# A change to a kernel

A Trainium2 kernel in Tile for eight cores. Each change is traced through the code before it is run; then its result is given, and at the end why.

## The inputs

From the reference program:

~~~python
D_MODEL = 1024
BATCH = 1
SEQ = 512
DEPTH = 1
N_FOURIER_GROUPS = 4
FOURIER_GROUP_DIM = 128
FOURIER_WIDTH = N_FOURIER_GROUPS * FOURIER_GROUP_DIM
DIL_PATTERNS = ((128, 1), (512, 4), (2048, 16))
N_DIL_GROUPS = 3
HEADS_PER_DIL_GROUP = 4
DIL_HEAD_DIM = 64
DIL_HEADS = N_DIL_GROUPS * HEADS_PER_DIL_GROUP
DIL_WIDTH = DIL_HEADS * DIL_HEAD_DIM
DIL_OUT_WIDTH = HEADS_PER_DIL_GROUP * DIL_HEAD_DIM
MEM_LEN = 256
MEM_HEADS = 4
MEM_HEAD_DIM = 128
MEM_WIDTH = MEM_HEADS * MEM_HEAD_DIM
N_BRANCHES = 3
COL_A_END = FOURIER_WIDTH
COL_B_END = COL_A_END + 3 * DIL_WIDTH
COL_C_END = COL_B_END + MEM_WIDTH
COL_TOTAL = COL_C_END + N_BRANCHES * D_MODEL
REL_BUCKETS = 32
REL_MAX_DIST = 1024
PEER_HEADS = 8
PEER_KEYS = 128
PEER_EXPERTS = PEER_KEYS * PEER_KEYS
PEER_QUERY_DIM = 128
PEER_HALF = PEER_QUERY_DIM // 2
PEER_TOPK = 16
PEER_CHUNK = 128
ALPHA = (2.0 * DEPTH) ** 0.25
BETA = (8.0 * DEPTH) ** -0.25
LN_EPS = 1e-5
NEG_INF = -1e30
_drawn_inputs = setup_float32
def setup_float32(seed: int = 0) -> dict:
    key = jax.random.key(0)
    ks = jax.random.split(key, 24)
    f32 = jnp.float32
    def nrm(k, shape, scale):
        return jax.random.normal(k, shape, f32) * scale
    return {
        "x": nrm(ks[0], (BATCH, SEQ, D_MODEL), 1.0),
        "mem": nrm(ks[1], (BATCH, MEM_LEN, D_MODEL), 1.0),
        "rel_bias": nrm(ks[2], (REL_BUCKETS, DIL_HEADS), 0.5),
        "ln0_g": 1.0 + nrm(ks[3], (D_MODEL,), 0.02),
        "ln0_b": nrm(ks[4], (D_MODEL,), 0.02),
        "w_in": nrm(ks[5], (DEPTH, D_MODEL, COL_TOTAL), D_MODEL ** -0.5),
        "b_in": nrm(ks[6], (DEPTH, COL_TOTAL), 0.02),
        "w_a": nrm(ks[7], (DEPTH, FOURIER_WIDTH, D_MODEL), FOURIER_WIDTH ** -0.5),
        "w_b": nrm(ks[8], (DEPTH, DIL_OUT_WIDTH, D_MODEL), DIL_OUT_WIDTH ** -0.5),
        "w_c": nrm(ks[9], (DEPTH, MEM_WIDTH, D_MODEL), MEM_WIDTH ** -0.5),
        "w_mem_kv": nrm(ks[10], (DEPTH, D_MODEL, 2 * MEM_WIDTH), D_MODEL ** -0.5),
        "w_o": nrm(ks[11], (DEPTH, D_MODEL, D_MODEL), BETA * D_MODEL ** -0.5),
        "ln1_g": 1.0 + nrm(ks[12], (DEPTH, D_MODEL), 0.02),
        "ln1_b": nrm(ks[13], (DEPTH, D_MODEL), 0.02),
        "w_pq": nrm(ks[14], (DEPTH, D_MODEL, PEER_HEADS * PEER_QUERY_DIM), D_MODEL ** -0.5),
        "sub_keys1": nrm(ks[15], (DEPTH, PEER_KEYS, PEER_HALF), PEER_HALF ** -0.5),
        "sub_keys2": nrm(ks[16], (DEPTH, PEER_KEYS, PEER_HALF), PEER_HALF ** -0.5),
        "u_tab": nrm(ks[17], (DEPTH, PEER_EXPERTS, D_MODEL), D_MODEL ** -0.5),
        "v_tab": nrm(ks[18], (DEPTH, PEER_EXPERTS, D_MODEL), BETA),
        "ln2_g": 1.0 + nrm(ks[19], (DEPTH, D_MODEL), 0.02),
        "ln2_b": nrm(ks[20], (DEPTH, D_MODEL), 0.02),
    }
def setup_float32(seed=0):
    import zlib
    import numpy as np
    out = dict(_drawn_inputs(seed))
    spreads = {}
    factors = {'b_in': 3.191, 'ln2_g': 2.836, 'ln2_b': 2.949}
    for name, (base, spread) in spreads.items():
        noise = np.random.default_rng([zlib.crc32(name.encode()), seed]).standard_normal(out[name].shape)
        drawn = base * np.exp(spread * noise) if base else spread * noise
        out[name] = __import__('jax').numpy.asarray(drawn.astype(out[name].dtype))
    for name, factor in factors.items():
        out[name] = (out[name] * factor).astype(out[name].dtype)
    return out
def setup_inputs():
    return {k: jnp.asarray(v).astype(jnp.bfloat16) for k, v in setup_float32(0).items()}
~~~

## The kernel

This version passes the check below. Parts that the changes do not touch are left out, as marked.

~~~python
import math
import numpy as np
import ml_dtypes
import concourse.bass as bass
import concourse.tile as tile
from concourse import mybir, masks
BF = mybir.dt.bfloat16
F32 = mybir.dt.float32
U32 = mybir.dt.uint32
AF = mybir.ActivationFunctionType
ALU = mybir.AluOpType
AX = mybir.AxisListType
P = 128
ALPHA = 2.0 ** 0.25
EPS = 1e-5
# ... lines 16 to 19 left out
def _bucket(rel):
    half, max_exact = 16, 8
# ... lines 22 to 49 left out
def _dft_seq():
# ... lines 51 to 53 left out
    for h in range(2):
        cols = tok[h * 256:(h + 1) * 256]
# ... lines 56 to 71 left out
def kernel(tc, ins, outs):
    nc = tc.nc
    out = outs[0]
    PE, DVE, ACT, POOL, SP = nc.tensor, nc.vector, nc.scalar, nc.gpsimd, nc.sync
    ohd = nc.inline_tensor(_onehot_table(), name="ohtab")
    dftd = nc.inline_tensor(_dft_seq(), name="dftseq")
    cbd = nc.inline_tensor(_const_bf(), name="constbf")
    x = ins["x"][0, :, :]
    w_in = ins["w_in"][0, :, :]
    b_in = ins["b_in"][0, :]
    pid = nc.partition_id()
    half = pid // 4
    u = pid % 4
    from contextlib import ExitStack
    es = ExitStack()
    with es:
        per = es.enter_context(tc.sbuf_pool(name="per", bufs=1))
        big = es.enter_context(tc.sbuf_pool(name="big", bufs=1))
        mid_cm = tc.sbuf_pool(name="mid", bufs=1, side="right")
        mid = mid_cm.__enter__()
        ps = es.enter_context(tc.psum_pool(name="ps", bufs=1))
# ... lines 93 to 98 stand in the diff
            return mm([P, 1024], BF, "tp", 2)
        def a2a(outap, inap, **kw):
            with tc.collective(replica_groups=GROUPS, shared_outs=[outap], sems=1) as cc:
                (recv,) = cc.sems
                inc = cc.remote_dma_broadcast_einops(outap, inap, remote_sem=recv, **kw)
# ... lines 104 to 168 stand in the diff
        def hankel(start, m):
            v = flat[bass.ds(start, m * 256)].rearrange("(t c) -> t c", c=256)[:, 0:P]
            v = v.unsqueeze(0).to_broadcast([P, m, P])
            pairs = [list(e) for e in v.ap]
            pairs[0] = [1, P]
            return bass.AP(v.tensor, v.offset, pairs)
# ... lines 175 to 192 stand in the diff
        wc = mid.tile([P, 4, 1024], BF, name="wc")
# ... lines 194 to 277 stand in the diff
            for kk in range(4):
                for m in range(2):
                    k = k2 * 4 + kk
                    PE.transpose(tp[:, kk * 256 + m * P:kk * 256 + (m + 1) * P], memt[:, m, k * P:(k + 1) * P], ident)
            ACT.copy(memT[:, k2 * 4:(k2 + 1) * 4, :].rearrange("p k c -> p (k c)"), tp[:])
# ... lines 283 to 306 left out
        def scoreB(l):
            sc = mm([P, 1024], F32, "sc", 1)
# ... lines 309 to 316 left out
            DVE.tensor_reduce(out=nm[:], in_=sc[:, 0:768], axis=AX.X, op=ALU.max, negate=True)
            pe = early.tile([P, 768], BF, name="pe", bufs=2)
            den = early.tile([P, 1], F32, name="den", bufs=2)
            ACT.activation(pe[:], sc[:, 0:768], AF.Exp, bias=nm[:], accum_out=den[:])
            rd = early.tile([P, 1], F32, name="rd", bufs=2)
# ... lines 322 to 355 stand in the diff
            cl = slice(l * P, (l + 1) * P)
            PE.matmul(scc[:, 0:256], qcT[:, cl], KcT[:, :], start=True, stop=True)
            nm = early.tile([P, 1], F32, name="nmc", bufs=2)
            DVE.tensor_reduce(out=nm[:], in_=scc[:, 0:256], axis=AX.X, op=ALU.max, negate=True)
# ... lines 360 to 369 left out
        gsend = early.tile([P, 8, 3, 64], BF, name="gsend")
        def gate(b):
            pz = proj(lambda k: wG[:, k, b, :], full, 128, 512)
            ACT.activation(gsend[:, :, b, :], pz[:].rearrange("p (s t) -> p s t", s=8), AF.Tanh, bias=bGh[:, b:b + 1], scale=0.5)
# ... lines 374 to 379 left out
        def pvB(l):
            tp = tpt()
            for m in range(6):
                PE.transpose(tp[:, m * P:(m + 1) * P], peB[l][:, m * P:(m + 1) * P], ident)
            pT = early.tile([P, 6, P], BF, name="pT", bufs=2)
            DVE.tensor_copy(out=pT[:].rearrange("p m c -> p (m c)"), in_=tp[:, 0:768])
            return pT
        def pvB2(l, pT):
            po = mm()
            for m in range(6):
                vv = V0[:, m, :] if m < 4 else V12[:, l, m - 4, :]
                PE.matmul(po[0:64, 0:P], vv, pT[:, m, :], start=(m == 0), stop=(m == 5))
            for hh in range(2):
                DVE.tensor_copy(out=osend[0:64, hh * 4 + l * 2:hh * 4 + l * 2 + 2, 2, :], in_=po[0:64, 0:P].rearrange("p (a t) -> p a t", a=2))
        def pvC(l):
            tp = tpt()
# ... lines 396 to 398 left out
            ACT.copy(pT[:].rearrange("p m c -> p (m c)"), tp[:, 0:256])
            return pT
        def pvC2(l, pT):
            po = mm()
            for m in range(2):
                PE.matmul(po[:, 0:P], Vc[:, m, :], pT[:, m, :], start=(m == 0), stop=(m == 1))
# ... lines 405 to 429 stand in the diff
        rso = early.tile([P, 1], F32, name="rso")
        rstd(rso[0:64, :], mvo[0:64, 1:2], 64)
        xor = early.tile([64, 1024], F32, name="xor")
        DVE.tensor_scalar(xor[:], xo[:], mvo[0:64, 0:1], rso[0:64, :], ALU.subtract, ALU.mult)
        pxo = mm()
        for k in range(8):
            PE.transpose(pxo[:, k * 64:(k + 1) * 64], xor[:, k * P:(k + 1) * P], identf[0:64, 0:64])
        xresT = per.tile([P, 8, 64], F32, name="xresT")
        ga0 = early.tile([P, 16], F32, name="ga0")
# ... lines 439 to 444 stand in the diff
            for k in range(8):
                PE.transpose(tp[:, k * P:(k + 1) * P], uraws[i][:, k * P:(k + 1) * P], ident)
            if i % 2 == 0:
# ... lines 448 to 462 stand in the diff
        oselb = per.tile([P, 2, 64], BF, name="oselb")
        ov = orecv[:].rearrange("p (h u) f -> p h u f", h=2)
        DVE.tensor_copy(out=osel[:].rearrange("p u b t -> p u (b t)"), in_=ov[:, bass.ds(half, 1), :, 0:128].rearrange("p h u f -> p (h u) f"))
        ovb = orecv[0:64, :, 128:192].rearrange("p (h u e) f -> p h u e f", h=2, e=2)
        for e in range(2):
            DVE.tensor_copy(out=oselb[e * 64:(e + 1) * 64, :, :], in_=ovb[:, bass.ds(half, 1), :, e, :].rearrange("p h u f -> p (h u) f"))
        msum = []
        gv = grecv[:].rearrange("p r (b t) -> p r b t", b=3)
        for b, w in enumerate((wa, wc, wb)):
            nu = 4 if b < 2 else 2
            py = mm()
# ... lines 474 to 479 left out
            msum.append(mb)
# ... lines 481 to 483 left out
        DVE.tensor_add(mT[:], msum[0][:], msum[2][:])
        pmo = mm()
# ... lines 486 to 493 stand in the diff
            return ap.unsqueeze(2).to_broadcast([P, 8, n])
        xs2 = late.tile([P, 2, 8, 64], F32, name="xs2", tag="k4")
        DVE.scalar_tensor_tensor(out=xs2[:, 0, :, :], in0=pmo[:].rearrange("p (k t) -> p k t", k=8), scalar=0.5, in1=xresT[:], op0=ALU.mult, op1=ALU.add)
        ACT.activation(xs2[:, 1, :, :], xs2[:, 0, :, :], AF.Square)
        pst = mm([P, 1024], F32, "sc", 1)
# ... lines 499 to 501 left out
        x1 = xs2[:, 0, :, :]
        mean = pst[:, 0:64]
        msq = late.tile([P, 64], F32, name="msq")
        ACT.activation(msq[:], mean, AF.Square)
        DVE.tensor_tensor(out=x1, in0=x1, in1=bk(mean, 64), op=ALU.subtract)
# ... lines 507 to 517 stand in the diff
        h1f = late.tile([P, 8, 512], BF, name="h1f")
        a2a(h1f[:], hhl[:, 0, :, :].rearrange("p k t -> p (k t)"), repeat="R p f -> S p R f")
        resf = late.tile([P, 8, 64], F32, name="resf", tag="g2", bufs=8)
        POOL.tensor_scalar_mul(resf[:], h1T[:], ALPHA)
        reshl = late.tile([P, 2, 8, 64], BF, name="reshl")
        POOL.tensor_copy(out=reshl[:, 0, :, :], in_=resf[:])
# ... lines 524 to 531 stand in the diff
                for k in range(8):
                    PE.matmul(pq[:, h * 64:(h + 1) * 64], wpq[:, k, h * P:(h + 1) * P], hhl[:, j, k, :], start=(j == 0 and k == 0), stop=(j == 1 and k == 7))
        qhi = late.tile([P, 512], BF, name="qhi")
        ACT.copy(qhi[:], pq[:])
        qlo = late.tile([P, 512], BF, name="qlo")
        DVE.tensor_tensor(out=qlo[:], in0=pq[:], in1=qhi[:], op=ALU.subtract)
# ... lines 538 to 549 left out
        late2 = es.enter_context(tc.sbuf_pool(name="late2", bufs=1, side="right", reuse_waits="tile"))
        Vt = late.tile([P, 16, 1024], BF, name="Vt")
        vr = ins["v_tab"][0, :, :].rearrange("(i j) d -> j i d", j=P)
        for i in range(4):
            SP.dma_start(out=Vt[:, i * 4:(i + 1) * 4, :], in_=vr[:, i * 4:(i + 1) * 4, :])
        act = late.tile([P, 16, 8, 64], BF, name="act")
        h1v = h1f[:].rearrange("p r (k t) -> p r k t", k=8)
        def ux(i):
            pu = mm()
# ... lines 559 to 565 stand in the diff
        for hh in range(4):
            for s in range(2):
# ... lines 568 to 570 left out
                DVE.match_replace(out=wk[:], in_to_replace=vals[:, hh, s, 0:8], in_values=sv, imm_value=-3e38)
# ... lines 572 to 580 stand in the diff
        ic = late.tile([P, 4, 16], U32, name="ic")
        for hh in range(4):
            cv = cand[:, hh, :]
# ... lines 584 to 588 left out
            DVE.max_index(out=ic[:, hh, 8:16], in_max=top[:, hh, 8:16], in_values=wk[:])
# ... lines 590 to 599 stand in the diff
        DVE.tensor_single_scalar(ab[:, 0, :], dec[:, 2, :], 5, ALU.logical_shift_right)
# ... lines 601 to 618 stand in the diff
            for hg in range(2):
                hs = slice(hg * 64, (hg + 1) * 64)
                PE.transpose(tp[hs, f * 64:(f + 1) * 64], lists[hs, f, :], ident[hs, hs])
        DVE.tensor_copy(out=lT[:].rearrange("p f t -> p (f t)"), in_=tp[:, 0:192])
        grs = [late2.tile([P, 8, 16, 16], BF, name="gr%d" % q) for q in range(4)]
        ohs = {}
        def onehots(q):
            ts = slice(q * 16, (q + 1) * 16)
            ohB = late2.tile([P, P, 16], BF, name="ohB", bufs=2)
            DVE.tensor_tensor(out=ohB[:], in0=iota16[:], in1=lT[:, 1, ts].unsqueeze(1).to_broadcast([P, P, 16]), op=ALU.is_equal)
            ohA = late2.tile([P, P, 16], BF, name="ohA", bufs=2)
            DVE.tensor_tensor(out=ohA[:], in0=iota16[:], in1=lT[:, 0, ts].unsqueeze(1).to_broadcast([P, P, 16]), op=ALU.is_equal)
            DVE.tensor_tensor(out=ohA[:], in0=ohA[:], in1=lT[:, 2, ts].unsqueeze(1).to_broadcast([P, P, 16]), op=ALU.mult)
            ohs[q] = (ohB, ohA)
        def gmat(q):
            ohB, ohA = ohs[q]
            gs = late2.tile([P, 8, 16, 16], BF, name="gs", bufs=2)
            for t4 in range(4):
                gp = mm()
                for tt in range(4):
                    t = t4 * 4 + tt
                    PE.matmul(gp[:, tt * P:(tt + 1) * P], ohB[:, :, t], ohA[:, :, t], start=True, stop=True)
                o = gs[:].rearrange("p s i t -> p t (s i)")[:, t4 * 4:(t4 + 1) * 4, :]
                ACT.copy(o, gp[:].rearrange("p (t e) -> p t e", t=4))
            a2a(grs[q][:].rearrange("p r i t -> p r (i t)"), gs[:].rearrange("p r i t -> p r (i t)"), rearrange="R p S f -> S p R f")
        gas = {}
        def gamul(q):
            gas[q] = late2.tile([P, 16, 8, 16], BF, name="ga", bufs=2)
            DVE.tensor_tensor(out=gas[q][:], in0=act[:, :, :, q * 16:(q + 1) * 16], in1=grs[q][:].rearrange("p r i t -> p i r t"), op=ALU.mult)
        onehots(0)
        gmat(0)
        ux(11)
        ux(12)
# ... lines 652 to 678 stand in the diff
        reds = {}
        def reduce1(q):
            pr = mm([P, 1024], F32, "sc", 1)
            acc = pr[:, 0:128]
# ... lines 683 to 692 left out
        def reduce2(q):
            pr, x2, xr2 = reds[q]
            st = pr[:, 512:544]
            PE.matmul(st, onesf[:, :], xr2[:].rearrange("p s t -> p (s t)"), start=True, stop=True)
            x2c = x2[:, 0, :, :]
            msq = late.tile([P, 16], F32, name="msq2", bufs=2)
            ACT.activation(msq[:], st[:, 0:16], AF.Square)
            DVE.tensor_tensor(out=x2c, in0=x2c, in1=bk(st[:, 0:16], 16), op=ALU.subtract)
# ... lines 701 to 719 stand in the diff
        def outp(q):
            for r in range(4):
                for a in range(2):
# ... lines 723 to 739 stand in the diff
        ogather(3)
        outp(3)
~~~

## The check

Each version is built for the chip and then run in the instruction-level simulator with its race detector on. The run must end, and the outputs must be finite and agree with the reference within bounds. A version can fail by a data race, a semaphore race, a deadlock, NaN or inf, wrong values, a read of memory that it has not written, or a refusal by the build. The simulator fills memory that was never written with NaN and refuses most reads of bytes that still belong to an earlier tile. Tile gives a tile its slot at its first write; tiles of one tag take their slots in the order in which the code first writes them, while other ready work may be reordered; a deadlock over slots is found when the kernel is built. The race detector takes semaphore waits and drains, with what follows from them, as order. Queue order serves between TensorE's matmuls and transposes, except in the row-tile case below; on another engine it does not order a compute instruction's write after an earlier compute instruction's read, whatever the distance. It also counts as data races, when nothing orders them, two engines on one PSUM bank and 32-partition quadrant, reads included; two matmuls from different row tiles of one tiling mode into one bank and quadrant; and two Pool instructions in which different Q7 cores both read or both write the same 16 partitions, the cores being counted from each operand's start partition. A wait on an engine's compute instruction covers its earlier compute instructions. Most reads of SBUF or PSUM bytes last written under another tensor's name are refused, padding included.

## Change 1, to the kernel above

~~~diff
--- before.py
+++ after.py
@@ -93,6 +93,7 @@
         dram = es.enter_context(tc.tile_pool(name="dram", bufs=1, space=bass.MemoryType.DRAM))
         early_cm = tc.sbuf_pool(name="early", bufs=1)
         early = early_cm.__enter__()
+        es.enter_context(tc.manual_schedule())
         def mm(shape=(P, 512), dt=F32, name="mm", bufs=4):
             return ps.tile(list(shape), dt, name=name, tag=name, bufs=bufs)
         def tpt():
@@ -104,65 +105,122 @@
                 cc.wait_inc(recv, inc, acquire=[outap])
         xr = x.rearrange("(i r) d -> r i d", r=4)
         xt = [early.tile([P, 1024], BF, name="xt%d" % r) for r in range(4)]
-        for r in range(2):
+        for r in range(4):
             SP.dma_start(out=xt[r][:], in_=xr[r, :, :])
         cb = per.tile([P, 640], BF, name="cb")
-        SP.dma_start(out=cb[:], in_=cbd[:, :])
-        for r in range(2, 4):
-            SP.dma_start(out=xt[r][:], in_=xr[r, :, :])
+        oht = early.tile([33, 9 * 256], BF, name="oht", tag="s1")
+        ACT.dma_start(out=cb[:], in_=cbd[:, :])
+        ACT.dma_start(out=oht[:], in_=ohd[:, :])
         ident = cb[:, 0:128]
         iota = cb[:, 128:256]
         dc = cb[:, 256:512]
         anti = cb[:, 512:640]
-        rw = early.tile([64, P], BF, name="rw")
+        rw = early.tile([32, P], BF, name="rw")
+        rw2 = early.tile([32, P], BF, name="rw2")
         relb = early.tile([33, 3], BF, name="relb")
+        mhalf = per.tile([P, 1], F32, name="mhalf")
+        ones1 = per.tile([1, P], BF, name="ones1")
+        onesf = per.tile([P, P], F32, name="onesf")
+        keys = per.tile([P, 2, P], BF, name="keys")
         POOL.memset(rw[:], 0.0)
         POOL.memset(relb[:], 1.0)
+        POOL.memset(mhalf[:], -0.5)
         with nc.allow_non_contiguous_dma(reason="small bias columns"):
             POOL.dma_start(out=relb[0:32, :], in_=ins["rel_bias"][:, :].rearrange("b (g j) -> b g j", g=3)[:, :, bass.ds(u, 1)].rearrange("b g j -> b (g j)"))
         POOL.dma_start(out=rw[0:8, :], in_=ins["ln0_g"][:].rearrange("(k p) -> k p", p=P))
         POOL.dma_start(out=rw[8:16, :], in_=ins["ln0_b"][:].rearrange("(k p) -> k p", p=P))
-        POOL.dma_start(out=rw[53:62, 0:64], in_=b_in[512:2816].rearrange("(g j c) -> g j c", g=9, j=4)[:, bass.ds(u, 1), :].rearrange("g j c -> (g j) c"))
-        POOL.dma_start(out=rw[48:49, :], in_=b_in[0:512].rearrange("(g c) -> g c", g=4)[bass.ds(u, 1), :])
-        POOL.dma_start(out=rw[49:50, :], in_=b_in[2816:3328].rearrange("(g c) -> g c", g=4)[bass.ds(u, 1), :])
-        POOL.dma_start(out=rw[50:53, :], in_=b_in[3328:6400].rearrange("(b s c) -> b s c", b=3, s=8)[:, bass.ds(pid, 1), :].rearrange("b s c -> (b s) c"))
-        bV = early.tile([1, 192], BF, name="bV")
-        POOL.dma_start(out=bV[:].rearrange("o (g c) -> o g c", g=3), in_=b_in[2048:2816].rearrange("(o g j c) -> o g j c", o=1, g=3, j=4)[:, :, bass.ds(u, 1), :].rearrange("o g j c -> o g (j c)"))
-        POOL.dma_start(out=rw[16:24, :], in_=ins["ln1_g"][0, :].rearrange("(k p) -> k p", p=P))
-        POOL.dma_start(out=rw[24:32, :], in_=ins["ln1_b"][0, :].rearrange("(k p) -> k p", p=P))
-        POOL.dma_start(out=rw[32:40, :], in_=ins["ln2_g"][0, :].rearrange("(k p) -> k p", p=P))
-        POOL.dma_start(out=rw[40:48, :], in_=ins["ln2_b"][0, :].rearrange("(k p) -> k p", p=P))
-        oht = early.tile([33, 9 * 256], BF, name="oht", tag="s1")
-        ACT.dma_start(out=oht[:], in_=ohd[:, :])
+        POOL.dma_start(out=rw[16:17, :], in_=b_in[0:512].rearrange("(g c) -> g c", g=4)[bass.ds(u, 1), :])
+        POOL.dma_start(out=rw[17:18, :], in_=b_in[2816:3328].rearrange("(g c) -> g c", g=4)[bass.ds(u, 1), :])
+        POOL.dma_start(out=rw[18:21, :], in_=b_in[3328:6400].rearrange("(b s c) -> b s c", b=3, s=8)[:, bass.ds(pid, 1), :].rearrange("b s c -> (b s) c"))
+        POOL.dma_start(out=rw[21:30, 0:64], in_=b_in[512:2816].rearrange("(g j c) -> g j c", g=9, j=4)[:, bass.ds(u, 1), :].rearrange("g j c -> (g j) c"))
         memt = early.tile([P, 2, 1024], BF, name="memt")
         SP.dma_start(out=memt[:], in_=ins["mem"][0, :, :].rearrange("(m p) d -> p m d", p=P))
-        wkv = early.tile([P, 8, 2, P], BF, name="wkv")
-        wkv_src = ins["w_mem_kv"][0, :, :].rearrange("(k p) (s g c) -> p k s g c", p=P, s=2, g=4)
-        for s in range(2):
-            SP.dma_start(out=wkv[:, :, s, :], in_=wkv_src[:, :, s, bass.ds(u, 1), :].rearrange("p k g c -> p k (g c)"))
         wB = early.tile([P, 8, 9, 64], BF, name="wB")
         w_in_k = w_in.rearrange("(k p) c -> k p c", p=P)
         for k in range(8):
             src = w_in_k[k, :, 512:2816].rearrange("p (g j c) -> p g j c", g=9, j=4)[:, :, bass.ds(u, 1), :]
             SP.dma_start(out=wB[:, k, :, :], in_=src.rearrange("p g j c -> p g (j c)"))
+        wA = early.tile([P, 8, P], BF, name="wA")
+        SP.dma_start(out=wA[:], in_=w_in[:, 0:512].rearrange("(k p) (g c) -> p k g c", p=P, g=4)[:, :, bass.ds(u, 1), :].rearrange("p k g c -> p k (g c)"))
+        wkv = early.tile([P, 8, 2, P], BF, name="wkv")
+        wkv_src = ins["w_mem_kv"][0, :, :].rearrange("(k p) (s g c) -> p k s g c", p=P, s=2, g=4)
+        for s in range(2):
+            SP.dma_start(out=wkv[:, :, s, :], in_=wkv_src[:, :, s, bass.ds(u, 1), :].rearrange("p k g c -> p k (g c)"))
+        wC = early.tile([P, 8, P], BF, name="wC")
+        SP.dma_start(out=wC[:], in_=w_in[:, 2816:3328].rearrange("(k p) (g c) -> p k g c", p=P, g=4)[:, :, bass.ds(u, 1), :].rearrange("p k g c -> p k (g c)"))
+        def rstd(dst, ve, n=P):
+            POOL.tensor_tensor(out=dst, in0=ve, in1=mhalf[0:n, :], op=ALU.pow)
+        def bn(src, n, name):
+            st = early.tile([P, 2, 6], F32, name=name + "st", bufs=2)
+            for c in range(2):
+                DVE.bn_stats(st[0:n, c, :], src[:, c * 512:(c + 1) * 512])
+            mv = early.tile([P, 2], F32, name=name + "mv", bufs=2)
+            DVE.bn_aggr(mv[0:n, :], st[0:n, :, :].rearrange("p a b -> p (a b)"))
+            DVE.tensor_scalar_add(mv[0:n, 1:2], mv[0:n, 1:2], EPS)
+            return mv
+        acc = early.tile([P, 4], F32, name="acc")
+        junk = early.tile([P, 1024], BF, name="junk")
+        rsx = [early.tile([P, 1], F32, name="rsx%d" % r) for r in range(4)]
+        bank = [mm([P, 1024], BF, "mm", 4) for _ in range(4)]
         btab = early.tile([1, 9 * 256], BF, name="btab")
-        for c in range(5):
-            n0, n1 = c * 512, min((c + 1) * 512, 9 * 256)
-            pb = mm()
-            for (a, b, g) in ((0, 1792, 0), (1792, 2048, 1), (2048, 2304, 2)):
-                lo, hi = max(a, n0), min(b, n1)
-                if lo < hi:
-                    PE.matmul(pb[0:1, lo - n0:hi - n0], relb[:, g:g + 1], oht[:, lo:hi], start=True, stop=True)
-            if c % 2 == 0:
-                ACT.copy(btab[:, n0:n1], pb[0:1, 0:n1 - n0])
+        def astats(j, r):
+            ACT.activation(junk[:], xt[r][:], AF.Identity, accum_out=acc[:, 2 * j:2 * j + 1])
+            ACT.activation(junk[:], xt[r][:], AF.Square, accum_out=acc[:, 2 * j + 1:2 * j + 2])
+        def table(n0, n1):
+            pb = mm([P, 1024], F32, "sc", 1)
+            for c0 in range(n0, n1, 512):
+                for (a, b, g) in ((0, 1792, 0), (1792, 2048, 1), (2048, 2304, 2)):
+                    lo, hi = max(a, c0), min(b, min(c0 + 512, n1))
+                    if lo < hi:
+                        PE.matmul(pb[0:1, lo - n0:hi - n0], relb[:, g:g + 1], oht[:, lo:hi], start=True, stop=True)
+            ACT.copy(btab[:, n0:n1], pb[0:1, 0:n1 - n0])
+        def norm(r, mean):
+            DVE.tensor_scalar(xt[r][:], xt[r][:], mean, rsx[r][:], ALU.subtract, ALU.mult)
+            for k in range(8):
+                PE.transpose(bank[k // 2][:, (k % 2) * 512 + r * P:(k % 2) * 512 + (r + 1) * P], xt[r][:, k * P:(k + 1) * P], ident)
+        mean13 = {}
+        def mstats(j, r):
+            mean13[r] = early.tile([P, 1], F32, name="mean%d" % r)
+            DVE.tensor_scalar_mul(mean13[r][:], acc[:, 2 * j:2 * j + 1], 1.0 / 1024.0)
+            msq = early.tile([P, 1], F32, name="msq%d" % r)
+            DVE.tensor_scalar(msq[:], mean13[r][:], mean13[r][:], EPS, ALU.mult, ALU.subtract)
+            vv = early.tile([P, 1], F32, name="vv%d" % r)
+            DVE.scalar_tensor_tensor(out=vv[:], in0=acc[:, 2 * j + 1:2 * j + 2], scalar=1.0 / 1024.0, in1=msq[:], op0=ALU.mult, op1=ALU.subtract)
+            rstd(rsx[r][:], vv[:])
+        mv0 = bn(xt[0], P, "l0")
+        rstd(rsx[0][:], mv0[:, 1:2])
+        astats(0, 1)
+        table(0, 1024)
+        mv2 = bn(xt[2], P, "l0")
+        rstd(rsx[2][:], mv2[:, 1:2])
+        norm(0, mv0[:, 0:1])
+        astats(1, 3)
+        mstats(0, 1)
+        norm(2, mv2[:, 0:1])
+        norm(1, mean13[1][:])
+        mstats(1, 3)
+        norm(3, mean13[3][:])
+        pt = tpt()
+        PE.transpose(pt[:, 0:32], rw[:, :], ident[0:32, 0:32])
+        cols = per.tile([P, 32], F32, name="cols")
+        ACT.copy(cols[:], pt[:, 0:32])
+        h0T = early.tile([P, 8, 512], BF, name="h0T")
+        for k in range(8):
+            src = bank[k // 2][:, (k % 2) * 512:(k % 2 + 1) * 512]
+            if k // 2 % 2 == 0:
+                ACT.activation(h0T[:, k, :], src, AF.Identity, bias=cols[:, 8 + k:9 + k], scale=cols[:, k:k + 1])
             else:
-                DVE.tensor_copy(out=btab[:, n0:n1], in_=pb[0:1, 0:n1 - n0])
+                DVE.tensor_scalar(h0T[:, k, :], src, cols[:, k:k + 1], cols[:, 8 + k:9 + k], ALU.mult, ALU.add)
+        hQ = early.tile([P, 8, 256], BF, name="hQ")
+        DVE.tensor_copy(out=hQ[:], in_=h0T[:].rearrange("p k (h c) -> p k h c", h=2)[:, :, bass.ds(half, 1), :].rearrange("p k h c -> p k (h c)"))
+        bAf, bCf = cols[:, 16:17], cols[:, 17:18]
+        bBf = cols[:, 21:30]
+        table(1024, 2048)
+        table(2048, 2304)
         bscr = dram.tile([1, 9 * 256], BF, name="bscr")
         SP.dma_start(out=bscr[:, :], in_=btab[:])
-        wA = early.tile([P, 8, P], BF, name="wA")
-        SP.dma_start(out=wA[:], in_=w_in[:, 0:512].rearrange("(k p) (g c) -> p k g c", p=P, g=4)[:, :, bass.ds(u, 1), :].rearrange("p k g c -> p k (g c)"))
-        wC = early.tile([P, 8, P], BF, name="wC")
-        SP.dma_start(out=wC[:], in_=w_in[:, 2816:3328].rearrange("(k p) (g c) -> p k g c", p=P, g=4)[:, :, bass.ds(u, 1), :].rearrange("p k g c -> p k (g c)"))
+        dft = early.tile([P, 4, 2, 256], BF, name="dft")
+        SP.dma_start(out=dft[:].rearrange("p r s c -> p (r s c)"), in_=dftd[bass.ds(half, 1), :, :].rearrange("o p f -> p (o f)"))
         flat = bscr[:, :].rearrange("a b -> (a b)")
         B0 = early.tile([P, 2, 4, P], BF, name="B0")
         B12 = early.tile([P, 2, P], BF, name="B12")
@@ -175,18 +233,16 @@
         for l in range(2):
             SP.dma_start(out=B0[:, l, :, :], in_=hankel((3 - l - 2 * half) * 256, 4))
         SP.dma_start(out=B12[:], in_=hankel(7 * 256, 2))
-        dft = early.tile([P, 4, 2, 256], BF, name="dft")
-        SP.dma_start(out=dft[:].rearrange("p r s c -> p (r s c)"), in_=dftd[bass.ds(half, 1), :, :].rearrange("o p f -> p (o f)"))
+        wG = early.tile([P, 8, 3, P], BF, name="wG")
+        for b in range(3):
+            SP.dma_start(out=wG[:, :, b, :], in_=w_in[:, 3328 + b * 1024:3328 + (b + 1) * 1024].rearrange("(k p) (s c) -> p k s c", p=P, s=8)[:, :, bass.ds(pid, 1), :].rearrange("p k s c -> p k (s c)"))
         xo = early.tile([64, 1024], BF, name="xo")
         xs = x.rearrange("(a i r) d -> r a i d", a=2, r=4)
         SP.dma_start(out=xo[:], in_=xs[bass.ds(pid // 2, 1), bass.ds(pid % 2, 1), :, :].rearrange("r a i d -> (r a i) d"))
-        wG = early.tile([P, 8, 3, P], BF, name="wG")
-        for b in range(3):
-            SP.dma_start(out=wG[:, :, b, :], in_=w_in[:, 3328 + b * 1024:3328 + (b + 1) * 1024].rearrange("(k p) (s c) -> p k s c", p=P, s=8)[:, :, bass.ds(pid, 1), :].rearrange("p k s c -> p k (s c)"))
         ur = ins["u_tab"][0, :, :].rearrange("(i j) d -> i j d", j=P)
         uraws = {}
         def uload(i):
-            uraws[i] = per.tile([P, 1024], BF, name="uraw", bufs=4)
+            uraws[i] = per.tile([P, 1024], BF, name="uraw", bufs=6)
             SP.dma_start(out=uraws[i][:], in_=ur[i, :, :])
         wa = mid.tile([P, 4, 1024], BF, name="wa")
         SP.dma_start(out=wa[:], in_=ins["w_a"][0, :, :].rearrange("(k p) d -> p k d", p=P))
@@ -194,84 +250,27 @@
         SP.dma_start(out=wc[:], in_=ins["w_c"][0, :, :].rearrange("(k p) d -> p k d", p=P))
         wb = mid.tile([P, 2, 1024], BF, name="wb")
         SP.dma_start(out=wb[:], in_=ins["w_b"][0, :, :].rearrange("(k p) d -> p k d", p=P))
-        keys = per.tile([P, 2, P], BF, name="keys")
+        wo = mid.tile([P, 8, 1024], BF, name="wo")
+        SP.dma_start(out=wo[:], in_=ins["w_o"][0, :, :].rearrange("(k p) d -> p k d", p=P))
         POOL.memset(keys[:], 0.0)
         SP.dma_start(out=keys[:, 0, 0:64], in_=ins["sub_keys1"][0, :, :])
         SP.dma_start(out=keys[:, 1, 64:128], in_=ins["sub_keys2"][0, :, :])
-        for i in range(4):
+        for i in range(6):
             uload(i)
-        wo = mid.tile([P, 8, 1024], BF, name="wo")
-        SP.dma_start(out=wo[:], in_=ins["w_o"][0, :, :].rearrange("(k p) d -> p k d", p=P))
         wpq = mid.tile([P, 8, 1024], BF, name="wpq")
         SP.dma_start(out=wpq[:], in_=ins["w_pq"][0, :, :].rearrange("(k p) d -> p k d", p=P))
-        ones1 = per.tile([1, P], BF, name="ones1")
+        bV = early.tile([1, 192], BF, name="bV")
+        POOL.dma_start(out=bV[:].rearrange("o (g c) -> o g c", g=3), in_=b_in[2048:2816].rearrange("(o g j c) -> o g j c", o=1, g=3, j=4)[:, :, bass.ds(u, 1), :].rearrange("o g j c -> o g (j c)"))
+        bGh = early.tile([P, 3], F32, name="bGh")
         POOL.memset(ones1[:], 1.0)
-        onesf = per.tile([P, P], F32, name="onesf")
         POOL.memset(onesf[:], 1.0 / 1024.0)
+        POOL.dma_start(out=rw2[0:8, :], in_=ins["ln1_g"][0, :].rearrange("(k p) -> k p", p=P))
+        POOL.dma_start(out=rw2[8:16, :], in_=ins["ln1_b"][0, :].rearrange("(k p) -> k p", p=P))
+        POOL.dma_start(out=rw2[16:24, :], in_=ins["ln2_g"][0, :].rearrange("(k p) -> k p", p=P))
+        POOL.dma_start(out=rw2[24:32, :], in_=ins["ln2_b"][0, :].rearrange("(k p) -> k p", p=P))
         osend = early.tile([P, 8, 3, 64], BF, name="osend")
         POOL.memset(osend[:], 0.0)
-        cols = per.tile([P, 64], F32, name="cols")
-        mhalf = per.tile([P, 64], F32, name="mhalf")
-        POOL.memset(mhalf[:], -0.5)
-        def rstd(dst, ve, n=P, w=1):
-            POOL.tensor_tensor(out=dst, in0=ve, in1=mhalf[0:n, 0:w], op=ALU.pow)
-        h0T = early.tile([P, 8, 512], BF, name="h0T")
-        mean4 = early.tile([P, 4], F32, name="mean4")
-        var4 = early.tile([P, 4], F32, name="var4")
-        rs4 = early.tile([P, 4], F32, name="rs4")
-        acc = early.tile([P, 4], F32, name="acc")
-        junk = early.tile([P, 1024], BF, name="junk")
-        m2 = early.tile([P, 2], F32, name="m2")
-        def bn(src, n, name):
-            st = early.tile([P, 2, 6], F32, name=name + "st", bufs=2)
-            for c in range(2):
-                DVE.bn_stats(st[0:n, c, :], src[:, c * 512:(c + 1) * 512])
-            mv = early.tile([P, 2], F32, name=name + "mv", bufs=2)
-            DVE.bn_aggr(mv[0:n, :], st[0:n, :, :].rearrange("p a b -> p (a b)"))
-            DVE.tensor_scalar_add(mv[0:n, 1:2], mv[0:n, 1:2], EPS)
-            return mv
-        bank = [mm([P, 1024], BF, "mm", 4) for _ in range(4)]
-        for j, r in enumerate((1, 3)):
-            ACT.activation(junk[:], xt[r][:], AF.Identity, accum_out=acc[:, 2 * j:2 * j + 1])
-            ACT.activation(junk[:], xt[r][:], AF.Square, accum_out=acc[:, 2 * j + 1:2 * j + 2])
-        rsx = [early.tile([P, 1], F32, name="rsx%d" % r) for r in range(4)]
-        def norm(r, mean):
-            DVE.tensor_scalar(xt[r][:], xt[r][:], mean, rsx[r][:], ALU.subtract, ALU.mult)
-            for k in range(8):
-                PE.transpose(bank[k // 2][:, (k % 2) * 512 + r * P:(k % 2) * 512 + (r + 1) * P], xt[r][:, k * P:(k + 1) * P], ident)
-        mvs = {}
-        for r in (0, 2):
-            mvs[r] = bn(xt[r], P, "l0")
-            rstd(rsx[r][:], mvs[r][:, 1:2])
-        mean13 = {}
-        for j, r in enumerate((1, 3)):
-            mean13[r] = early.tile([P, 1], F32, name="mean%d" % r)
-            DVE.tensor_scalar_mul(mean13[r][:], acc[:, 2 * j:2 * j + 1], 1.0 / 1024.0)
-            msq = early.tile([P, 1], F32, name="msq%d" % r)
-            DVE.tensor_scalar(msq[:], mean13[r][:], mean13[r][:], EPS, ALU.mult, ALU.subtract)
-            vv = early.tile([P, 1], F32, name="vv%d" % r)
-            DVE.scalar_tensor_tensor(out=vv[:], in0=acc[:, 2 * j + 1:2 * j + 2], scalar=1.0 / 1024.0, in1=msq[:], op0=ALU.mult, op1=ALU.subtract)
-            rstd(rsx[r][:], vv[:])
-            if r == 1:
-                norm(0, mvs[0][:, 0:1])
-                norm(2, mvs[2][:, 0:1])
-                norm(1, mean13[1][:])
-        norm(3, mean13[3][:])
-        pt = tpt()
-        PE.transpose(pt[:, 0:64], rw[:, :], ident[0:64, 0:64])
-        ACT.copy(cols[:], pt[:, 0:64])
-        for k in range(8):
-            src = bank[k // 2][:, (k % 2) * 512:(k % 2 + 1) * 512]
-            if k % 2 == 0:
-                ACT.activation(h0T[:, k, :], src, AF.Identity, bias=cols[:, 8 + k:9 + k], scale=cols[:, k:k + 1])
-            else:
-                DVE.tensor_scalar(h0T[:, k, :], src, cols[:, k:k + 1], cols[:, 8 + k:9 + k], ALU.mult, ALU.add)
-        hQ = early.tile([P, 8, 256], BF, name="hQ")
-        DVE.tensor_copy(out=hQ[:], in_=h0T[:].rearrange("p k (h c) -> p k h c", h=2)[:, :, bass.ds(half, 1), :].rearrange("p k h c -> p k (h c)"))
-        bAf, bCf = cols[:, 48:49], cols[:, 49:50]
-        bBf = cols[:, 53:62]
-        bGh = early.tile([P, 3], F32, name="bGh")
-        POOL.tensor_scalar_mul(bGh[:], cols[:, 50:53], 0.5)
+        POOL.tensor_scalar_mul(bGh[:], cols[:, 18:21], 0.5)
         memT = early.tile([P, 8, 256], BF, name="memT", tag="s1")
         for k2 in range(2):
             tp = tpt()
@@ -322,34 +321,34 @@
             DVE.reciprocal(rd[:], den[:])
             DVE.tensor_scalar_mul(pe[:], pe[:], rd[:])
             return pe
+        V0 = early.tile([P, 4, 64], BF, name="V0")
+        V12 = early.tile([P, 2, 2, 64], BF, name="V12")
+        Vc = early.tile([P, 2, P], BF, name="Vc")
+        KcT = early.tile([P, 256], BF, name="KcT")
+        qcT = early.tile([P, 256], BF, name="qcT")
         peB = [scoreB(0)]
-        KcT = early.tile([P, 256], BF, name="KcT")
         pk = proj(lambda k: wkv[:, k, 0, :], lambda k: memT[:, k, :], 128, 256)
-        DVE.tensor_copy(out=KcT[:], in_=pk[:, 0:256])
-        qcT = early.tile([P, 256], BF, name="qcT")
+        ACT.copy(KcT[:], pk[:, 0:256])
         pz = proj(lambda k: wC[:, k, :], own, 128, 256)
         ACT.activation(qcT[:], pz[:, 0:256], AF.Identity, bias=bCf)
-        peB.append(scoreB(1))
-        V0 = early.tile([P, 4, 64], BF, name="V0")
         pv = mm()
         for r in range(4):
             for k in range(8):
                 PE.matmul(pv[:, r * 64:(r + 1) * 64], h0T[:, k, r * P:(r + 1) * P], wBf[:, k, 384:448], start=(k == 0), stop=False)
             PE.matmul(pv[:, r * 64:(r + 1) * 64], ones1[:, :], bV[:, 0:64], start=False, stop=True)
-        ACT.copy(V0[:].rearrange("p r c -> p (r c)"), pv[:, 0:256])
-        V12 = early.tile([P, 2, 2, 64], BF, name="V12")
+        DVE.tensor_copy(out=V0[:].rearrange("p r c -> p (r c)"), in_=pv[:, 0:256])
+        peB.append(scoreB(1))
         pv = mm()
         for l in range(2):
             for k in range(8):
                 PE.matmul(pv[:, l * P:(l + 1) * P], hQ[:, k, l * P:(l + 1) * P], wBf[:, k, 448:576], start=(k == 0), stop=False)
             PE.matmul(pv[:, l * P:(l + 1) * P], ones1[:, :], bV[:, 64:192], start=False, stop=True)
-        ACT.copy(V12[:].rearrange("p l g c -> p (l g c)"), pv[:, 0:256])
-        Vc = early.tile([P, 2, P], BF, name="Vc")
+        DVE.tensor_copy(out=V12[:].rearrange("p l g c -> p (l g c)"), in_=pv[:, 0:256])
         pk = mm()
         for m in range(2):
             for k in range(8):
                 PE.matmul(pk[:, m * P:(m + 1) * P], memT[:, k, m * P:(m + 1) * P], wkv[:, k, 1, :], start=(k == 0), stop=(k == 7))
-        DVE.tensor_copy(out=Vc[:].rearrange("p m c -> p (m c)"), in_=pk[:, 0:256])
+        ACT.copy(Vc[:].rearrange("p m c -> p (m c)"), pk[:, 0:256])
         cscale = 128.0 ** -0.5
         def scoreC(l):
             scc = mm()
@@ -405,25 +404,21 @@
             for hh in range(2):
                 ACT.copy(osend[:, hh * 4 + l * 2:hh * 4 + l * 2 + 2, 1, :], po[:, 0:P].rearrange("p (a t) -> p a t", a=2))
         pTB = [pvB(0)]
-        gate(0)
-        pTB.append(pvB(1))
         pTC = [pvC(0), pvC(1)]
         pvB2(0, pTB[0])
-        gate(1)
-        pvB2(1, pTB[1])
-        pvC2(0, pTC[0])
-        pvC2(1, pTC[1])
+        pTB.append(pvB(1))
         po = mm()
         for r in range(4):
             for s in range(2):
                 PE.matmul(po[:, 0:256], PQ[:, r, s * P:(s + 1) * P], dft[:, r, s, :], start=(r == 0 and s == 0), stop=(r == 3 and s == 1))
+        pvC2(0, pTC[0])
+        pvC2(1, pTC[1])
         ACT.copy(osend[:, 0:4, 0, :], po[:, 0:256].rearrange("p (a t) -> p a t", a=4))
-        DVE.tensor_copy(out=osend[:, 4:8, 0, :], in_=po[:, 0:256].rearrange("p (a t) -> p a t", a=4))
-        gate(2)
+        ACT.copy(osend[:, 4:8, 0, :], po[:, 0:256].rearrange("p (a t) -> p a t", a=4))
+        pvB2(1, pTB[1])
         orecv = per.tile([P, 8, 192], BF, name="orecv")
         grecv = per.tile([P, 8, 192], BF, name="grecv")
         a2a(orecv[:], osend[:].rearrange("p s b t -> p s (b t)"), rearrange="R p S f -> S p R f")
-        a2a(grecv[:], gsend[:].rearrange("p s b t -> p s (b t)"), rearrange="R p S f -> S p R f")
         identf = per.tile([P, P], F32, name="identf")
         DVE.tensor_copy(out=identf[:], in_=ident)
         mvo = bn(xo, 64, "lo")
@@ -439,6 +434,9 @@
         DVE.tensor_scalar_mul(ga0[:], cols[:, 0:16], ALPHA)
         DVE.tensor_tensor(out=xresT[:], in0=pxo[:].rearrange("p (k t) -> p k t", k=8), in1=ga0[:, 0:8].unsqueeze(2).to_broadcast([P, 8, 64]), op=ALU.mult)
         DVE.tensor_tensor(out=xresT[:], in0=xresT[:], in1=ga0[:, 8:16].unsqueeze(2).to_broadcast([P, 8, 64]), op=ALU.add)
+        for b in range(3):
+            gate(b)
+        a2a(grecv[:], gsend[:].rearrange("p s b t -> p s (b t)"), rearrange="R p S f -> S p R f")
         UT = big.tile([P, 16, 8, P], BF, name="UT")
         def utrans(i):
             tp = tpt()
@@ -448,15 +446,16 @@
                 ACT.copy(UT[:, i, :, :].rearrange("p k c -> p (k c)"), tp[:])
             else:
                 DVE.tensor_copy(out=UT[:, i, :, :].rearrange("p k c -> p (k c)"), in_=tp[:])
-            if i + 4 < 16:
-                uload(i + 4)
-        for i in range(6):
-            utrans(i)
+            if i + 6 < 16:
+                uload(i + 6)
         tp = tpt()
         KBD = per.tile([P, 256], BF, name="KBD")
         for s in range(2):
             PE.transpose(tp[:, s * P:(s + 1) * P], keys[:, s, :], ident)
+        PE.transpose(tp[:, 256:288], rw2[:, :], ident[0:32, 0:32])
         DVE.tensor_copy(out=KBD[:], in_=tp[:, 0:256])
+        c2 = per.tile([P, 32], F32, name="c2")
+        DVE.tensor_copy(out=c2[:], in_=tp[:, 256:288])
         early_cm.__exit__(None, None, None)
         late = es.enter_context(tc.sbuf_pool(name="late", bufs=1, reuse_waits="tile"))
         osel = per.tile([P, 4, 2, 64], BF, name="osel")
@@ -486,8 +485,6 @@
         for ko in range(8):
             for k in range(8):
                 PE.matmul(pmo[:, ko * 64:(ko + 1) * 64], wo[:, k, ko * P:(ko + 1) * P], mT[:, k, :], start=(k == 0), stop=(k == 7))
-        for i in range(6, 16):
-            utrans(i)
         def bk(ap, n):
             return ap.unsqueeze(1).to_broadcast([P, 8, n])
         def bt(ap, n):
@@ -507,11 +504,14 @@
         var = late.tile([P, 64], F32, name="var")
         DVE.scalar_tensor_tensor(out=var[:], in0=pst[:, 512:576], scalar=EPS, in1=msq[:], op0=ALU.add, op1=ALU.subtract)
         rs = late.tile([P, 64], F32, name="rs")
-        rstd(rs[:], var[:], w=64)
-        DVE.tensor_tensor(out=x1, in0=x1, in1=bt(cols[:, 16:24], 64), op=ALU.mult)
+        ACT.activation(rs[:], var[:], AF.Sqrt)
+        for i in range(10):
+            utrans(i)
+        DVE.tensor_tensor(out=x1, in0=x1, in1=bt(c2[:, 0:8], 64), op=ALU.mult)
         h1T = late.tile([P, 8, 64], F32, name="h1T", tag="g2", bufs=8)
+        DVE.reciprocal(rs[:], rs[:])
         DVE.tensor_tensor(out=h1T[:], in0=x1, in1=bk(rs[:], 64), op=ALU.mult)
-        DVE.tensor_tensor(out=h1T[:], in0=h1T[:], in1=bt(cols[:, 24:32], 64), op=ALU.add)
+        DVE.tensor_tensor(out=h1T[:], in0=h1T[:], in1=bt(c2[:, 8:16], 64), op=ALU.add)
         hhl = late.tile([P, 2, 8, 64], BF, name="hhl")
         ACT.copy(hhl[:, 0, :, :], h1T[:])
         DVE.tensor_tensor(out=hhl[:, 1, :, :], in0=h1T[:], in1=hhl[:, 0, :, :], op=ALU.subtract)
@@ -524,8 +524,8 @@
         POOL.tensor_tensor(out=reshl[:, 1, :, :], in0=resf[:], in1=reshl[:, 0, :, :], op=ALU.subtract)
         iota16 = late.tile([P, P, 16], BF, name="iota16", tag="k4")
         POOL.tensor_copy(out=iota16[:], in_=iota.unsqueeze(2).to_broadcast([P, P, 16]))
-        etile = late.tile([P, 4, 16], F32, name="etile")
-        POOL.memset(etile[:], math.e)
+        iota64 = late.tile([P, 16, 64], BF, name="iota64")
+        POOL.tensor_copy(out=iota64[:], in_=iota[:, 0:16].unsqueeze(2).to_broadcast([P, 16, 64]))
         pq = mm()
         for h in range(8):
             for j in range(2):
@@ -559,7 +559,9 @@
             for k in range(8):
                 PE.matmul(pu[:].rearrange("p (r t) -> p r t", r=8), UT[:, i, k, :], h1v[:, :, k, :], start=(k == 0), stop=(k == 7))
             ACT.activation(act[:, i, :, :].rearrange("p r t -> p (r t)"), pu[:], AF.Gelu)
-        for i in range(11):
+        for i in range(10, 16):
+            utrans(i)
+        for i in range(7):
             ux(i)
         vals = late.tile([P, 4, 2, 16], F32, name="vals")
         idx = late.tile([P, 4, 2, 16], U32, name="idx")
@@ -572,9 +574,9 @@
                 DVE.max(out=vals[:, hh, s, 8:16], in_=wk[:])
                 DVE.max_index(out=idx[:, hh, s, 0:8], in_max=vals[:, hh, s, 0:8], in_values=sv)
                 DVE.max_index(out=idx[:, hh, s, 8:16], in_max=vals[:, hh, s, 8:16], in_values=wk[:])
-        idf = late.tile([P, 4, 2, 16], BF, name="idf")
-        DVE.tensor_copy(out=idf[:], in_=idx[:])
-        cand = late.tile([P, 4, 80], F32, name="cand")
+        idf = late.tile([P, 2, 16, 4], BF, name="idf")
+        DVE.tensor_copy(out=idf[:], in_=idx[:].rearrange("p h s a -> p s a h"))
+        cand = late2.tile([P, 4, 80], F32, name="cand")
         for (p0, a0, na, nb) in ((0, 0, 2, 16), (32, 2, 2, 8), (48, 4, 4, 4), (64, 8, 8, 2)):
             DVE.tensor_tensor(out=cand[:, :, p0:p0 + na * nb].rearrange("p h (a b) -> p h a b", a=na), in0=vals[:, :, 0, a0:a0 + na].unsqueeze(3).to_broadcast([P, 4, na, nb]), in1=vals[:, :, 1, 0:nb].unsqueeze(2).to_broadcast([P, 4, na, nb]), op=ALU.add)
         top = late.tile([P, 4, 16], F32, name="top")
@@ -590,10 +592,12 @@
         lists = late.tile([P, 3, 64], BF, name="lists")
         ex = late.tile([P, 4, 16], F32, name="ex")
         POOL.tensor_tensor(out=ex[:], in0=top[:], in1=top[:, :, 0:1].to_broadcast([P, 4, 16]), op=ALU.subtract)
-        POOL.tensor_tensor(out=ex[:], in0=etile[:], in1=ex[:], op=ALU.pow)
+        ACT.activation(ex[:], ex[:], AF.Exp)
+        for i in range(7, 11):
+            ux(i)
         icf = ic[:].rearrange("p h k -> p (h k)")
-        dec = late.tile([P, 4, 64], U32, name="dec")
-        ab = late.tile([P, 2, 64], U32, name="ab")
+        dec = late2.tile([P, 4, 64], U32, name="dec")
+        ab = late2.tile([P, 2, 64], U32, name="ab")
         DVE.tensor_single_scalar(dec[:, 0, :], icf, 4, ALU.logical_shift_right)
         DVE.tensor_scalar(dec[:, 1, :], icf, 15, 16, ALU.bitwise_and, ALU.bitwise_or)
         DVE.tensor_tensor(out=dec[:, 2, :], in0=dec[:, 1, :], in1=dec[:, 0, :], op=ALU.logical_shift_left)
@@ -601,18 +605,19 @@
         DVE.tensor_single_scalar(dec[:, 3, :], dec[:, 2, :], 31, ALU.bitwise_and)
         DVE.tensor_tensor(out=dec[:, 1, :], in0=dec[:, 3, :], in1=dec[:, 0, :], op=ALU.logical_shift_right)
         DVE.tensor_single_scalar(ab[:, 1, :], dec[:, 1, :], 15, ALU.bitwise_and)
-        abf = late.tile([P, 2, 64], BF, name="abf")
-        DVE.tensor_copy(out=abf[:], in_=ab[:])
+        abf = late.tile([P, 2, 16, 4], BF, name="abf")
+        DVE.tensor_copy(out=abf[:], in_=ab[:].rearrange("p s (h k) -> p s k h", h=4))
         for s in range(2):
             oh = late.tile([P, 16, 64], BF, name="oh", tag="g2", bufs=8)
-            DVE.tensor_tensor(out=oh[:], in0=abf[:, s, :].unsqueeze(1).to_broadcast([P, 16, 64]), in1=iota16[:].rearrange("p j t -> p (j t)")[:, 0:256].rearrange("p (j t) -> p j t", t=16)[:, :, 0:1].to_broadcast([P, 16, 64]), op=ALU.is_equal)
-            DVE.tensor_tensor(out=oh[:].rearrange("p a (h k) -> p a h k", h=4), in0=oh[:].rearrange("p a (h k) -> p a h k", h=4), in1=idf[:, :, s, :].rearrange("p h a -> p a h").unsqueeze(3).to_broadcast([P, 16, 4, 16]), op=ALU.mult)
-            with nc.allow_low_precision(reason="exact small integers"):
-                DVE.tensor_reduce(out=lists[:, s, :], in_=oh[:].rearrange("p a t -> p t a"), axis=AX.X, op=ALU.add)
+            DVE.tensor_tensor(out=oh[:], in0=abf[:, s, :, :].rearrange("p k h -> p (k h)").unsqueeze(1).to_broadcast([P, 16, 64]), in1=iota64[:], op=ALU.is_equal)
+            DVE.tensor_tensor(out=oh[:].rearrange("p a (k h) -> p a k h", h=4), in0=oh[:].rearrange("p a (k h) -> p a k h", h=4), in1=idf[:, s, :, :].unsqueeze(2).to_broadcast([P, 16, 16, 4]), op=ALU.mult)
+            for w in (8, 4, 2):
+                DVE.tensor_tensor(out=oh[:, 0:w, :], in0=oh[:, 0:w, :], in1=oh[:, w:2 * w, :], op=ALU.add)
+            DVE.tensor_tensor(out=lists[:, s, :], in0=oh[:, 0, :], in1=oh[:, 1, :], op=ALU.add)
         sm = late.tile([P, 4], F32, name="sm")
         DVE.reduce_sum(out=sm[:], in_=ex[:], axis=AX.X)
         DVE.reciprocal(sm[:], sm[:])
-        DVE.tensor_tensor(out=lists[:, 2, :].rearrange("p (h k) -> p h k", h=4), in0=ex[:], in1=sm[:].unsqueeze(2).to_broadcast([P, 4, 16]), op=ALU.mult)
+        DVE.tensor_tensor(out=lists[:, 2, :].rearrange("p (k h) -> p h k", h=4), in0=ex[:], in1=sm[:].unsqueeze(2).to_broadcast([P, 4, 16]), op=ALU.mult)
         lT = late.tile([P, 3, 64], BF, name="lT")
         tp = tpt()
         for f in range(3):
@@ -652,27 +657,27 @@
         onehots(1)
         gmat(1)
         ux(13)
-        ux(14)
         onehots(2)
         gmat(2)
+        ux(14)
         ux(15)
+        gamul(0)
         onehots(3)
         gmat(3)
-        yss, yrs, o2s, oalls = {}, {}, {}, {}
+        yss, yrs, o2s, oalls, pys = {}, {}, {}, {}, {}
         def vpart(q, d0):
-            py = mm()
-            for d in range(4):
+            if d0 % 4 == 0:
+                pys[q] = mm()
+            py = pys[q]
+            for d in range(d0 % 4, d0 % 4 + 2):
                 for i in range(16):
-                    PE.matmul(py[:, d * P:(d + 1) * P], Vt[:, i, (d0 + d) * P:(d0 + d + 1) * P], gas[q][:, i, :, :].rearrange("p r t -> p (r t)"), start=(i == 0), stop=(i == 15))
+                    PE.matmul(py[:, d * P:(d + 1) * P], Vt[:, i, (d0 // 4 * 4 + d) * P:(d0 // 4 * 4 + d + 1) * P], gas[q][:, i, :, :].rearrange("p r t -> p (r t)"), start=(i == 0), stop=(i == 15))
             if d0 == 0:
                 yss[q] = late.tile([P, 8, 8, 16], BF, name="ys", tag="g2", bufs=8)
-            o = yss[q][:, :, d0:d0 + 4, :].rearrange("p s d t -> p d s t")
-            v = py[:].rearrange("p (d s t) -> p d s t", d=4, s=8)
-            if d0 == 0:
-                ACT.copy(o, v)
-            else:
-                for z in range(2):
-                    (ACT.copy if z else DVE.tensor_copy)(o[:, 2 * z:2 * z + 2], v[:, 2 * z:2 * z + 2])
+            if d0 % 4 == 2:
+                o = yss[q][:, :, d0 - 2:d0 + 2, :].rearrange("p s d t -> p d s t")
+                v = py[:].rearrange("p (d s t) -> p d s t", d=4, s=8)
+                (ACT.copy if d0 == 2 else DVE.tensor_copy)(o, v)
         def ysend(q):
             yrs[q] = late.tile([P, 8, 128], BF, name="yr", tag="g2", bufs=8)
             a2a(yrs[q][:], yss[q][:].rearrange("p s d t -> p s (d t)"), rearrange="R p S f -> S p R f")
@@ -701,19 +706,20 @@
             var = late.tile([P, 16], F32, name="var2", bufs=2)
             DVE.scalar_tensor_tensor(out=var[:], in0=st[:, 16:32], scalar=EPS, in1=msq[:], op0=ALU.add, op1=ALU.subtract)
             rs = late.tile([P, 16], F32, name="rs2", bufs=2)
-            rstd(rs[:], var[:], w=16)
-            DVE.tensor_tensor(out=x2c, in0=x2c, in1=bt(cols[:, 32:40], 16), op=ALU.mult)
+            ACT.activation(rs[:], var[:], AF.Sqrt)
+            DVE.tensor_tensor(out=x2c, in0=x2c, in1=bt(c2[:, 16:24], 16), op=ALU.mult)
+            DVE.reciprocal(rs[:], rs[:])
             DVE.tensor_tensor(out=x2c, in0=x2c, in1=bk(rs[:], 16), op=ALU.mult)
             o2 = late.tile([P, 8, 16], BF, name="o2", bufs=2)
-            DVE.tensor_tensor(out=o2[:], in0=x2c, in1=bt(cols[:, 40:48], 16), op=ALU.add)
+            DVE.tensor_tensor(out=o2[:], in0=x2c, in1=bt(c2[:, 24:32], 16), op=ALU.add)
             o2s[q] = o2
         def ogather(q):
-            tp = tpt()
-            for d in range(8):
-                PE.transpose(tp[0:16, d * P:(d + 1) * P], o2s[q][:, d, :], ident)
             orow = late.tile([16, 1024], BF, name="orow", tag="g2", bufs=8)
-            ACT.copy(orow[:, 0:512], tp[0:16, 0:512])
-            DVE.tensor_copy(out=orow[:, 512:1024], in_=tp[0:16, 512:1024])
+            for z in range(2):
+                tp = tpt()
+                for d in range(4):
+                    PE.transpose(tp[0:16, d * P:(d + 1) * P], o2s[q][:, z * 4 + d, :], ident)
+                (ACT.copy if z else DVE.tensor_copy)(orow[:, z * 512:(z + 1) * 512], tp[0:16, 0:512])
             oalls[q] = late.tile([P, 1024], BF, name="oall", tag="g2", bufs=8)
             a2a(oalls[q][:], orow[:], repeat="R t f -> S (R t) f")
         dst = out[0, :, :].rearrange("(a i r) d -> r a i d", a=2, r=4)
@@ -723,17 +729,22 @@
                     R = r * 2 + a
                     (SP if a == 0 else ACT).dma_start(out=dst[r, a, q * 16:(q + 1) * 16, :], in_=oalls[q][R * 16:(R + 1) * 16, :])
         for q in range(4):
-            gamul(q)
+            if q:
+                gamul(q)
             vpart(q, 0)
+            if q > 1:
+                ogather(q - 2)
+            vpart(q, 2)
+            vpart(q, 4)
             if q > 0:
                 reduce1(q - 1)
-            if q > 1:
-                outp(q - 2)
-            vpart(q, 4)
+            vpart(q, 6)
             ysend(q)
             if q > 0:
                 reduce2(q - 1)
-                ogather(q - 1)
+            if q > 1:
+                outp(q - 2)
+        ogather(2)
         outp(2)
         reduce1(3)
         reduce2(3)
~~~

### Trace

1. Hunks in order.
 - `es.enter_context(tc.manual_schedule())` fixes the instruction order.
 - Loads are reordered; `cb` and `oht` move to the ACT queue; `rw` splits into `rw` (32 rows) and `rw2`; `mhalf` shrinks to [P,1].
 - `table` uses tag `sc`; LN0 becomes `bn`, `astats`, `mstats`, `norm`; `cols` is 32 wide.
 - `uraw` goes to 6 buffers. Copies swap between ACT and DVE.
 - `pvB`, `pvC` and the gates move; `grecv` is exchanged later; `utrans` moves; `c2` is new.
 - `rstd` on wide tiles becomes Sqrt plus reciprocal; Exp replaces pow; `iota64` is new.
 - `cand`, `dec` and `ab` move to `late2`; `idf`, `abf` and `lists` use (k h) order; a tree replaces the reduce.
 - `vpart` runs in two-column parts; `ogather` uses two `tp` tiles; the last loop is reordered.

2. Column map. `rw` rows: 0-7 ln0_g, 8-15 ln0_b, 16 the A bias, 17 the C bias, 18-20 the gates, 21-29 the nine B rows. Readers: `cols[:, 16:17], cols[:, 17:18]`, `cols[:, 21:30]`, `cols[:, 18:21]`, LN0's `cols[:, k:k + 1]` and `cols[:, 8 + k:9 + k]`, and `ga0`'s `cols[:, 0:16]`. All agree. Rows 30-31 and the right half of rows 21-29 come from `POOL.memset(rw[:], 0.0)`. `rw2` has no memset, but four DMAs of 8 rows by 128 columns fill all 32 rows. The `c2` slices 0:8, 8:16, 16:24 and 24:32 match ln1_g, ln1_b, ln2_g and ln2_b. No unwritten byte is read.

3. Does `table` cross a bank or exceed its tile? `table(0, 1024)`: c0=0 writes 0-512 and c0=512 writes 512-1024 of a two-bank fp32 tile. `table(1024, 2048)`: 1024-1536, then 1536-1792 with g=0 and 1792-2048 with g=1, at local columns 512-768 and 768-1024. `table(2048, 2304)` writes local 0-256. Each matmul stays in one bank. The second `start=True` in a bank clears bits only, and no group there is still accumulating. Each ACT copy reads exactly what was written. All use `sc` with one buffer, and each copy follows its matmuls, so the slot is released.

4. LN0 under fixed order. PE: table(0), norm 0, 2, 1, 3, then the `rw` transpose. DVE: bn(0), bn(2), subtract 0, mstats(1), subtract 2, subtract 1, mstats(3), subtract 3. ACT: astats(1), table copy, astats(3). POOL: memsets, small DMAs, rstd 0, 2, 1, 3. `mstats(0, 1)` waits for astats(1), which precedes everything that waits on DVE in ACT's stream. `mean13[1]` exists before `norm(1, ...)`. No cycle. `mhalf` is filled before the first `rstd`, and every Pool compute operand here starts at partition 0, so the Q7 core mapping agrees between instructions.

5. Evacuation of `bank`: `k // 2 % 2 == 0` gives ACT banks 0 and 2, and DVE banks 1 and 3. Two engines never meet in one bank. The Trainium skill's PSUM page makes ACT against DVE in one bank a collision; here that pairing is absent.

6. Could program order deadlock over slots? PSUM tags: `mm` 4 banks, `sc` 2, `tp` 2, eight in all.
 - The four `bank` tiles are read before the next `mm` user.
 - Tag `pT`: the old order had pTB0 and pTB1 live when pTC0 was made; that the unseen `pvC` tile does not share those two buffers is likely, its line being left out. The new order has fewer `pvB` tiles live.
 - Tag `s1`: the last read of `oht` is table(2048), before `memT` is written.
 - `uraw`: `uload(i + 6)` follows the transposes of i. The first trip loads 6 after 0, the last loads 15 after 9, and utrans 10-15 load nothing. All 16 are loaded before `Vt` on SP.

7. Exchange order. POOL `rstd(rso...)` comes after the `orecv` exchange; `xor` waits for it, PE's `pxo` waits for `xor`, and the gates follow. `osend` is complete without any of these: `pvB2(1, pTB[1])` and both DFT copies precede the exchange in program order. `gsend` is filled by three gates before its own exchange. Every core runs the same sequence, and the data of each exchange is complete before it in that sequence, so no core waits on work queued behind its own wait.

8. Row tiles in the `KBD` bank. Keys transposes use all 128 rows; the `rw2` transpose has K=32 at row 0. Could that count as different row tiles of one mode? The row extents differ, so these are not two positions of one tiling mode, and both begin at row 0. DVE alone reads the bank, with `KBD` and then `c2`. `tp[:, 256:288]` starts on an even bf16 column with an even run, so the paired 2-byte transpose writes land correctly.

9. Sqrt paths. `rs = Sqrt(var)` followed by `DVE.reciprocal(rs[:], rs[:])` precedes the multiply both times. EPS is already added through `op0=ALU.add`. The sqrt error that the skill's ScalarE page measures, at most 58 ULP in [1,2), is far below bf16 rounding. Exp takes `top - max`, at most 0, giving the old `e ** x`. Neither yields inf.

10. Expert lists. `idf[p, s, a, h]` comes from `idx[p, h, s, a]`; `abf[p, s, k, h]` from `ab[p, s, (h k)]`. `oh[a, k, h]` is 1 where abf equals a, because `iota64[p, a, :]` is iota[a]. Multiplying by `idf[s, a, h]` broadcast over k gives the key index. The tree: w=8 adds 8-15 into 0-7, w=4 adds 4-7, w=2 adds 2-3, then rows 0 and 1. At most one of 16 terms is nonzero, and it is at most 127, so bf16 is exact. `lists[:, 2]` uses `(k h)` as well, so all three lists share one permutation, and `gmat` sums over those slots. The values hold.

11. `vpart` by hand. q=0: d0=0 makes `pys`, d=0,1; d0=2 gives d=2,3 on Vt columns 2 and 3, then ACT copies to `[0:4]`. d0=4: a new tile, d=0,1 on columns 4 and 5; d0=6: d=2,3 on 6 and 7, and DVE copies to `[4:8]`. Each 16-step group closes before the next `start=True`, so the cleared bits harm none. `gas[0]` is made after `ux(15)`, so all of `act` exists; `gamul` q=1,2,3 follows.

12. Tail order. reduce2(0) is at q=1, ogather(0) at q=2 before its outp(0); reduce2(1) at q=2, ogather(1) and outp(1) at q=3; ogather(2) and outp(2) after. `o2` has two buffers: reduce2(2) reuses slot 0 after ogather(0), and reduce2(3) reuses slot 1 after ogather(1). Tag `g2`, eight slots, from h1T on: h1T, resf, oh, oh, ys0, yr0, ys1, yr1, orow0, oall0, ys2, yr2, orow1, oall1, ys3, yr3, orow2, oall2, orow3, oall3. In the code orow1 comes after the last use of ys0 (sent at q=0); yr3 after that of yr1 (reduce1(1) at q=2); oall2 after that of oall0 (outp(0) at q=2); oall3 after that of yr2 (reduce1(2)). Every release precedes its reuse.

13. Space. `per` grows by two `uraw` buffers, 4096 bytes, less 224 for the smaller `mhalf`, with `c2` offset by the smaller `cols`. `late` gains `iota64` (2048) and loses `etile`, `cand`, `dec` and `ab` (256+1280+1024+512). `late2` as printed: 16384 for `gr`, 32768 for ohB, ohA, gs and ga, plus 2816, is 51968, inside the 53248 bytes of `mid`. `early` has unseen tiles, so the total cannot be formed. This stays a modest risk.

14. Names removed: `etile`, `rs4`, `mean4`, `var4`, `m2`, `mvs`. No printed line reads them now. `tensor_tensor` with bf16 output is not a reduction, so the dropped low-precision context is not missed.

15. Weighing. No certain fault was met. The riskiest new access is the reuse of `g2` under the fixed order; next are SBUF space and the mixed transposes in the `KBD` bank. The forecast is that the version passes.

Verdict before the run: it passes the check (chance of passing: 77 in 100).

### Result

The version passed the check.

## Why change 1 passed

A near version read memory that it had not written, or went out of bounds:

~~~text
concourse.bass_interp.WorkerFailure: Worker process crashed during simulation: 1 (exit code 1), 3 (exit code 1), 4 (exit code 1)
Worker 1 raised RuntimeError: Attempt to read data for sbuf tensor act_1212 (id: 143) accessed memory that's potentially conflicting with
- pT_574 (line 383, id: 93)
- pT_602 (line 383, id: 96)
~~~

From that version to this one:

~~~diff
--- before.py
+++ after.py
@@ -659,8 +659,8 @@
         ux(13)
         onehots(2)
-        gamul(0)
         gmat(2)
         ux(14)
         ux(15)
+        gamul(0)
         onehots(3)
         gmat(3)
~~~

The easiest place to break was `gamul(0)`, moved ahead of the final loop. It reads `act[:, :, :, q * 16:(q + 1) * 16]`, which spans all 16 slices of the second axis. Each slice `i` is written only by `ux(i)`, through `ACT.activation(act[:, i, :, :]...`. In this version `ux(14)` and `ux(15)` both stand before `gamul(0)`, and they are the last of the sixteen.

The near version put `gamul(0)` before `gmat(2)`, so slices 14 and 15 had no writer yet. A read that precedes its write in the code has nothing earlier to wait for; the later writes only have to follow it. `act` lives in `late`, opened after `early_cm.__exit__(None, None, None)`, so unwritten bytes can still be those of `early` tiles. The message agrees: the read of `act_1212` met `pT_574` and `pT_602`, and `pT` is allocated from `early`. That the bytes are in slices 14 and 15 is likely; the message does not name the slice.

The deciding rule is the check's, confirmed by the message: most reads of bytes that still belong to an earlier tile are refused, this one among them. Moving the call below `ux(15)` is the whole difference between the two versions.

On a chip. No chip run of this version is shown, and a pass in the simulator leaves that open.

The trace in hindsight. The forecast was right. Step 11 decided it: "`gas[0]` is made after `ux(15)`, so all of `act` exists". Step 15 named another access as the riskiest.

Step 12's list holds from h1T on. `vpart(q, 0)` calls `late.tile` for `ys`, but the first write of `ys` is the copy in `vpart(q, 2)`, after `ogather(q - 2)`, and a tile takes its slot at its first write.

Step 1 is false on one point: "`cb` and `oht` move to the ACT queue". `oht` was already loaded by `ACT.dma_start(out=oht[:], in_=ohd[:, :])`; only `cb` changed queue, and `oht` is merely loaded earlier.

Step 6 on `pvC`'s tile and step 13 on `early` rested on left-out lines. The pass settles, for the checker, the doubts over space and the `KBD` bank.

To carry over. When a consumer of a whole tile is moved earlier among the calls that fill it slice by slice, list the slices it reads and check that each one's writer stands before it in the code.
